# A change to a kernel

A Trainium2 kernel in Tile for eight cores. Each change is traced through the code before it is run; then its result is given, and at the end why.

## The inputs

From the reference program:

~~~python
D_MODEL = 2048
BATCH = 1
SEQ = 256
DEPTH = 1
GRID_W = 64
CTX_LEN = 256
HEAD_DIM = 128
MIX_WIDTH = D_MODEL
ATT_HEADS = MIX_WIDTH // 2 // HEAD_DIM
KV_HEADS = ATT_HEADS // 4
GROUP = ATT_HEADS // KV_HEADS
M_HEADS = (MIX_WIDTH - ATT_HEADS * HEAD_DIM) // HEAD_DIM
ATT_Q_W = ATT_HEADS * HEAD_DIM
KV_W = KV_HEADS * HEAD_DIM
M_W = M_HEADS * HEAD_DIM
N_GATES = 4 * M_HEADS
PROJ_WIDTH = ATT_Q_W + 2 * KV_W + 4 * M_W + N_GATES
SPLIT_POINTS = (ATT_Q_W, ATT_Q_W + KV_W, ATT_Q_W + 2 * KV_W, ATT_Q_W + 2 * KV_W + 2 * M_W,
                ATT_Q_W + 2 * KV_W + 3 * M_W, ATT_Q_W + 2 * KV_W + 4 * M_W)
AXIS_DIM = HEAD_DIM // 2
ROPE_THETA = 10000.0
Q_BLOCK = 128
MLSTM_CHUNK = 64
CONV_K = 5
D_FF = 256 * ((8 * D_MODEL // 3 + 255) // 256)
N_MOD = 9
RMS_EPS = 1e-6
kernel_name = 'hybrid_gqa_mlstm_macaron_dit_layer'
_drawn_inputs = setup_float32
def setup_float32(seed: int = 0) -> dict:
    key = jax.random.key(0)
    ks = jax.random.split(key, 20)
    D = D_MODEL
    nrm = lambda k, shape, scale: jax.random.normal(k, shape, jnp.float32) * scale
    f_bias = jnp.linspace(3.0, 6.0, M_HEADS, dtype=jnp.float32)
    gate_sel = jnp.array([0.0, 1.0, 0.0, 1.0], jnp.float32)
    gate_b = (nrm(ks[16], (DEPTH, 4, M_HEADS), 0.1)
              + gate_sel[None, :, None] * f_bias[None, None, :]).reshape(DEPTH, N_GATES)
    return {
        'x': nrm(ks[0], (BATCH, SEQ, D), 1.0),
        'c': nrm(ks[1], (BATCH, D), 1.0),
        'ctx': nrm(ks[2], (BATCH, CTX_LEN, D), 1.0),
        'c_ctx': nrm(ks[3], (D,), 1.0),
        'w_mod': nrm(ks[4], (DEPTH, D, N_MOD * D), 0.5 * D ** -0.5),
        'b_mod': nrm(ks[5], (DEPTH, N_MOD * D), 0.02),
        'g_norm': 1.0 + nrm(ks[6], (DEPTH, 3, D), 0.02),
        'w_ffn1_up': nrm(ks[7], (DEPTH, D, 2 * D_FF), D ** -0.5),
        'w_ffn1_down': nrm(ks[8], (DEPTH, D_FF, D), D_FF ** -0.5),
        'w_ffn2_up': nrm(ks[9], (DEPTH, D, 2 * D_FF), D ** -0.5),
        'w_ffn2_down': nrm(ks[10], (DEPTH, D_FF, D), D_FF ** -0.5),
        'w_in': nrm(ks[11], (DEPTH, D, PROJ_WIDTH), D ** -0.5),
        'q_gain': 1.0 + nrm(ks[12], (DEPTH, HEAD_DIM), 0.02),
        'k_gain': 1.0 + nrm(ks[13], (DEPTH, HEAD_DIM), 0.02),
        'conv_w': nrm(ks[14], (DEPTH, CONV_K, 2 * M_W), CONV_K ** -0.5),
        'conv_b': nrm(ks[15], (DEPTH, 2 * M_W), 0.02),
        'gate_b': gate_b,
        'm_gain': 1.0 + nrm(ks[17], (DEPTH, M_W), 0.02),
        'w_out': nrm(ks[18], (DEPTH, MIX_WIDTH, D), MIX_WIDTH ** -0.5),
        'g_final': 1.0 + nrm(ks[19], (D,), 0.02),
    }
def setup_float32(seed=0):
    import zlib
    import numpy as np
    out = dict(_drawn_inputs(seed))
    spreads = {}
    factors = {'b_mod': 3.204,
     'g_norm': 8.0,
     'q_gain': 8.0,
     'k_gain': 8.0,
     'conv_b': 64.0,
     'm_gain': 64.0,
     'g_final': 8.395,
     'conv_w': 4.446}
    for name, (base, spread) in spreads.items():
        noise = np.random.default_rng([zlib.crc32(name.encode()), seed]).standard_normal(out[name].shape)
        drawn = base * np.exp(spread * noise) if base else spread * noise
        out[name] = __import__('jax').numpy.asarray(drawn.astype(out[name].dtype))
    for name, factor in factors.items():
        out[name] = (out[name] * factor).astype(out[name].dtype)
    return out
def setup_inputs():
    return {k: jnp.asarray(v).astype(jnp.bfloat16) for k, v in setup_float32(0).items()}
~~~

## The kernel

This version passes the check below. Parts that the changes do not touch are left out, as marked.

~~~python
import math
import numpy as np
import ml_dtypes
import concourse.bass as bass
from concourse import mybir
F32 = mybir.dt.float32
BF = mybir.dt.bfloat16
ALU = mybir.AluOpType
ACT = mybir.ActivationFunctionType
AX = mybir.AxisListType
GROUPS = [list(range(8))]
D = 2048
KT = 16
FF = 704
EPS = 1e-6
HD = 128
LNSC = -0.5 * math.log(128.0)
# ... lines 18 to 49 left out
def kernel(tc, ins, outs):
# ... lines 51 to 58 left out
    with es:
        cp = es.enter_context(tc.sbuf_pool(name="const", bufs=1))
        wp = es.enter_context(tc.sbuf_pool(name="weights", bufs=1))
        xp = es.enter_context(tc.sbuf_pool(name="acts", bufs=1))
        sp = es.enter_context(tc.sbuf_pool(name="scratch", bufs=2))
        ps = es.enter_context(tc.psum_pool(name="ps", bufs=8))
        def bank(shape, dt=F32, name="bank"):
            return ps.tile(shape, dt, name=name, tag="b")
        def after(ins, earlier):
            tc.add_manual_dep(ins.ins, earlier.ins.name, mybir.DependencyInfo(mybir.DependencyClass.Sync, mybir.DependencyReason.DATA), reason="load pacing")
        held = []
# ... lines 70 to 81 left out
        def paced(t, src, depth=3):
            i = load(t, src)
            if len(flying) >= depth:
                after(i, flying[-depth])
            flying.append(i)
# ... lines 87 to 90 left out
        ident = cp.tile([128, 128], BF, name="ident")
# ... lines 92 to 97 left out
        for tt in range(2):
# ... lines 99 to 104 left out
        def load_wmod(ms, slot, ld=load):
            t = t16([128, KT, len(ms), 256], f"wmod{ms[0]}", slot)
            for i, m in enumerate(ms):
                for q in range(4):
                    ld(t[:, q * 4:(q + 1) * 4, i], wmv[:, q * 4:(q + 1) * 4, bass.ds(pid * 256 + m * D, 256)])
            return [t[:, :, i] for i in range(len(ms))]
# ... lines 111 to 131 left out
        for tt in range(2):
# ... lines 133 to 150 left out
        def rsqrt_act(dst, ssq, n, tag):
            p = dst.shape[0]
            nc.scalar.activation(dst, ssq, ACT.Ln, scale=1.0 / n, bias=epsc[0:p])
            nc.scalar.activation(dst, dst, ACT.Exp, scale=-0.5)
# ... lines 155 to 157 left out
        def evac(dst, src):
            evac_flip[0] ^= 1
            if evac_flip[0]:
                nc.scalar.activation(dst, src, ACT.Copy)
            else:
                nc.vector.tensor_copy(dst, src)
        E_ = mybir.EngineType
        region = [None]
        def fixed_order(*more):
            if region[0] is not None:
# ... lines 168 to 171 left out
        csf = cp.tile([128, KT, 2], F32, name="csf")
        nc.scalar.activation(csf[:].rearrange("p k v -> p v k"), craw[:], ACT.Silu)
        cs = cp.tile([128, KT, 2, 2], BF, name="cs")
        nc.vector.tensor_copy(cs[:, :, 0], csf[:])
        nc.vector.tensor_tensor(cs[:, :, 1], csf[:], cs[:, :, 0], op=ALU.subtract)
        pbm = bank([128, 64], BF, "pbm")
        bmT = cp.tile([128, 2, 9], F32, name="bmT")
        for j in range(2):
            nc.tensor.transpose(pbm[:, j * 16:j * 16 + 9], bm[:, j * 128:(j + 1) * 128], ident[0:9, 0:9])
        nc.vector.tensor_copy(bmT[:], pbm[:, 0:32].rearrange("p (j m) -> p j m", j=2)[:, :, 0:9])
        pgn = bank([128, 64], BF, "pgn")
        nc.tensor.transpose(pgn[:, 0:48], gn[:], ident[0:48, 0:48])
        gT = cp.tile([128, 3, 8, 2], F32, name="gT")
        nc.vector.tensor_copy(gT[:].rearrange("p i r j -> p (i r j)"), pgn[:, 0:48])
        def mods_matmul(wts, n, tag):
            pm = bank([128, n, 2, 2, 2], F32, "pm" + tag)
            def run(ms):
                for _ in one_by_one(ms):
                    pass
            def one_by_one(ms):
                for mi in ms:
                    for j in range(2):
                        for k in range(KT):
                            yield nc.tensor.matmul(pm[:, mi, j].rearrange("p a b -> p (a b)"), lhsT=wts[mi][:, k, j * 128:(j + 1) * 128],
                                             rhs=cs[:, k].rearrange("p a b -> p (a b)"), start=(k == 0), stop=(k == KT - 1))
            return pm, run, one_by_one
        def mods_mine(mine, pm, n, m0):
            for mi in range(n):
                nc.vector.tensor_tensor(mine[:, mi], pm[:, mi, :, 0],
                                        bmT[:, :, m0 + mi].unsqueeze(2).to_broadcast([128, 2, 2]), op=ALU.add)
            nc.vector.tensor_tensor(mine[:, 0:n], mine[:, 0:n], pm[:, :, :, 1], op=ALU.add)
# ... lines 203 to 208 left out
        def mods(wts, m0, tag):
            pm, run, _ = mods_matmul(wts, len(wts), tag)
            run(range(len(wts)))
            mine = cp.tile([128, len(wts), 2, 2], F32, name="mine" + tag)
            mods_mine(mine, pm, len(wts), m0)
            return mods_gather(mine, len(wts), tag)
        last_gain = [None]
        def gains_of(ev, ms, mg, i, vs, tag):
            res = {}
            for v in vs:
                G = cp.tile([128, 8, 2], F32, name=f"G{tag}{v}")
                nc.vector.scalar_tensor_tensor(G[:], in0=ev[:, :, mg, :, v], scalar=1.0, in1=gT[:, i], op0=ALU.add, op1=ALU.mult)
# ... lines 221 to 224 left out
        def gate_of(ev, m, v, half, tag):
            g = cp.tile([128, 8, 2], F32, name=f"gate{tag}{v}")
            nc.vector.tensor_scalar(g[:], ev[:, :, m, :, v], 0.5 if half else 1.0, None, op0=ALU.mult)
# ... lines 228 to 232 left out
        def token_norms(v):
            x = xt[v]
            ssq = sp.tile([128, 2], F32, name="ssqx", tag="ssqx")
            for tt in range(2):
                nc.scalar.activation(junk_x, x[:, tt], ACT.Square, accum_out=ssq[:, tt:tt + 1])
            r = sp.tile([128, 2], F32, name="rx", tag="rx")
            def scale():
                rsqrt_cols(r[:], ssq[:], D, "x")
                for tt in range(2):
                    nc.vector.tensor_scalar(x[:, tt], x[:, tt], r[:, tt:tt + 1], None, op0=ALU.mult)
            return scale
        def flip(v, q, tt):
            pt = bank([128, 8, 128], BF, "ptx")
            for kk in range(8):
                k = q * 8 + kk
                nc.tensor.transpose(pt[:, kk, :], xt[v][:, tt, k * 128:(k + 1) * 128], ident[:])
            evac(xn[q][:, :, v * 256 + tt * 128:v * 256 + (tt + 1) * 128], pt[:])
        def modulate(v, ks):
            G, S = gs1[v]
            for k in ks:
                h = xn[k // 8][:, k % 8, v * 256:(v + 1) * 256]
                nc.vector.tensor_scalar(h, h, G[:, k:k + 1], S[:, k:k + 1], op0=ALU.mult, op1=ALU.add)
        token_norms(0)()
        pmA, run_a, _ = mods_matmul(wmod0, 2, "A")
        run_a((0,))
        for q, tt in ((0, 0), (0, 1)):
# ... lines 259 to 261 left out
        mods_mine(mineA, pmA, 2, 0)
        for q, tt in ((1, 0), (1, 1)):
            flip(0, q, tt)
        scale_x1 = token_norms(1)
        warm0 = bank([128, 256], F32, "warm0")
        for _ in range(5):
# ... lines 268 to 273 left out
        for i in (1, 2):
            wu1.append(load_wu("w_ffn1_up", i, range(4), slot=1 + i))
        xown = cp.tile([64, D], BF, name="xown", tag="own")
# ... lines 277 to 279 left out
        small.append(lambda: load(sel[:], tabs["sel_b"][:, :]))
        ident_f = cp.tile([128, 128], F32, name="ident_f")
        small.append(lambda: load(ident_f[:], tabs["ident_f"][:, :]))
        masks = cp.tile([128, 2, 128], BF, name="masks")
        small.append(lambda: load(masks[:].rearrange("p a b -> p (a b)"), tabs["mask_b"][:, :]))
        edir = cp.tile([64, 2, 128], F32, name="edir")
        small.append(lambda: load(edir[:].rearrange("p a b -> p (a b)"), tabs["edir_f"][:, :]))
        rope = cp.tile([128, 2, 2, 128], F32, name="rope", tag="rope")
        small.append(lambda: load(rope[:].rearrange("p t a b -> p t (a b)"), tabs["rope_f"].rearrange("(t p) c -> p t c", p=128)))
        gains = cp.tile([128, 2, 128], BF, name="gains")
        small.append(lambda: load(gains[:, 0], ins["q_gain"][0].partition_broadcast(128)))
        small.append(lambda: load(gains[:, 1], ins["k_gain"][0].partition_broadcast(128)))
        gbr = cp.tile([128, 4], BF, name="gbr")
        for i, g in enumerate((1, 3, 0, 2)):
            small.append(lambda i=i, g=g: load(gbr[:, i:i + 1], ins["gate_b"][0, bass.ds(pid + g * 8, 1)].partition_broadcast(128)))
        cw = cp.tile([13, 128], BF, name="cw")
        small.append(lambda: load(cw[0:5, :], ins["conv_w"][0][:, bass.ds(pid * 128, 128)]))
        small.append(lambda: load(cw[5:10, :], ins["conv_w"][0][:, bass.ds(pid * 128 + 1024, 128)]))
        small.append(lambda: load(cw[10:12, :], ins["conv_b"][0].rearrange("(i c) -> i c", c=1024)[:, bass.ds(pid * 128, 128)]))
        small.append(lambda: load(cw[12:13, :], ins["m_gain"][0:1, bass.ds(pid * 128, 128)]))
        gfr = cp.tile([16, 128], BF, name="gfr")
        small.append(lambda: load(gfr[:], ins["g_final"].rearrange("(k p) -> k p", p=128)))
        wg32 = cp.tile([128, KT, 4, 8], BF, name="wg32")
        win = ins["w_in"][0].rearrange("(k p) c -> p k c", p=128)
        small.append(lambda: load(wg32[:].rearrange("p k g h -> p k (g h)"), win[:, :, 5632:5664]))
        wd1 = load_wd("w_ffn1_down", woven)
        wmod1 = load_wmod([2, 3], 0, woven)
        wmod1 += load_wmod([4], 1, paced)
        wi1 = t16([128, KT, 324], "wi1", 2)
        wi2 = t16([128, KT, 384], "wi2", 3)
        for t, c0, o, n in ((wi1, 132, pid * 64 + 1024, 64), (wi1, 196, pid * 128 + 3584, 128), (wi1, 0, pid * 128, 128),
                            (wi2, 256, pid * 128 + 2560, 128), (wi2, 128, pid * 128 + 1536, 128), (wi2, 0, pid * 128 + 4608, 128)):
            for q in range(4):
                paced(t[:, q * 4:(q + 1) * 4, c0:c0 + n], win[:, q * 4:(q + 1) * 4, bass.ds(o, n)])
        wmod2 = load_wmod([5, 6], 0, paced)
# ... lines 315 to 319 left out
        c40 = cp.tile([128, 1], F32, name="c40")
        nc.gpsimd.memset(c40[:], 40.0)
# ... lines 322 to 324 left out
        gfT = cp.tile([128, KT], F32, name="gfT")
        dg = cp.tile([128, 10, 128], BF, name="dg")
        ropeg = cp.tile([128, 2, 2, 2, 128], F32, name="ropeg")
        def mixer_constants():
# ... lines 329 to 331 left out
            pcw = bank([128, 64], BF, "pcw")
            nc.tensor.transpose(pcw[:, 0:13], cw[:], ident[0:13, 0:13])
            nc.tensor.transpose(pcw[:, 16:32], gfr[:], ident[0:16, 0:16])
            nc.vector.tensor_copy(cwT[:], pcw[:, 0:13])
            nc.vector.tensor_scalar(cb40[:], pcw[:, 10:12], 40.0, None, op0=ALU.add)
            nc.vector.tensor_copy(gfT[:], pcw[:, 16:32])
            for i in range(10):
                nc.vector.tensor_scalar(dg[:, i, :], ident[:], cwT[:, i:i + 1], None, op0=ALU.mult)
            for w in range(2):
                for tt in range(2):
                    nc.gpsimd.tensor_tensor(ropeg[:, w, tt, 0], rope[:, tt, 0], gains[:, w], op=ALU.mult)
                    gsw = gains[:, w].rearrange("p (a s d) -> p a s d", a=2, s=2)
                    for s in range(2):
                        nc.gpsimd.tensor_tensor(
                            ropeg[:, w, tt, 1].rearrange("p (a s d) -> p a s d", a=2, s=2)[:, :, s],
                            rope[:, tt, 1].rearrange("p (a s d) -> p a s d", a=2, s=2)[:, :, s],
                            gsw[:, :, 1 - s], op=ALU.mult)
        def ffn_up(act, wu, rhs, n, name, mid=None, rstd=None, first=0, hooks=None):
            for i, t in list(enumerate(wu))[first:]:
                wr = None
                if i == 2:
                    wr = xp.tile([128, KT, 2, 64], BF, name=name + "rem", tag="rem")
                    for q in range(4):
                        nc.gpsimd.tensor_copy(wr[:, q * 4:(q + 1) * 4], t[:, q * 4:(q + 1) * 4, :, 128:192])
                    if mid is not None:
                        mid()
                nb = 4 if i < 2 else 3
                banks = [bank([128, n], F32, "pu") for _ in range(nb)]
                cuts = [slice(0, 256), slice(256, 512)] if hooks and i == 0 else [slice(0, n)]
                for c in cuts:
                    for k in range(KT):
                        if k == 4 and i == 0 and mid is not None and rstd is not None:
# ... lines 364 to 366 left out
                        for b in range(nb):
                            w = t[:, k, b % 2, (b // 2) * 128:(b // 2 + 1) * 128] if b < 2 or i < 2 else wr[:, k].rearrange("p h c -> p (h c)")
                            nc.tensor.matmul(banks[b][:, c], lhsT=w, rhs=rhs(k)[:, c], start=(k == 0), stop=(k == KT - 1), skip_group_check=len(cuts) > 1)
                for f in range(2):
# ... lines 371 to 373 left out
                    s = sp.tile([128, 512], F32, name="silu_s", tag="silu_s", bufs=2)
                    if rstd is None:
                        nc.scalar.activation(s[0:m, 0:n], pa[0:m, :], ACT.Silu)
                        nc.vector.tensor_tensor(act[0:m, i * 2 + f, :], s[0:m, 0:n], pb, op=ALU.mult)
                        continue
                    w = n - 1
                    sh = sp.tile([128, 2], F32, name="shift", tag="shift")
                    nc.vector.tensor_copy(sh[0:m, 0:1], pa[0:m, w:n])
                    nc.vector.tensor_tensor(s[0:m, 0:w], pa[0:m, 0:w], rstd[0:m], op=ALU.mult)
                    nc.scalar.activation(s[0:m, 0:w], s[0:m, 0:w], ACT.Silu, bias=sh[0:m, 0:1])
                    nc.vector.tensor_copy(sh[0:m, 1:2], pb[:, w:n])
                    u = s[:, w:2 * w]
                    nc.vector.tensor_tensor(u[0:m], pb[:, 0:w], rstd[0:m] if m == 128 else rstd[64:128], op=ALU.mult)
                    nc.vector.scalar_tensor_tensor(act[0:m, i * 2 + f, :], in0=u[0:m], scalar=sh[0:m, 1:2], in1=s[0:m, 0:w], op0=ALU.add, op1=ALU.mult)
# ... lines 388 to 392 left out
        def down_block(part, c, tt, kl):
            b = bank([128, 512], F32, "pd")
            for j, (l, r) in enumerate(kl):
                nc.tensor.matmul(b[:], lhsT=l, rhs=r[:, c * 512:(c + 1) * 512], start=(j == 0), stop=(j == len(kl) - 1))
            evac(part[:, tt], b[:])
        def new_part():
            return sp.tile([128, 2, 512], BF, name="part", tag="part", bufs=4)
# ... lines 400 to 418 left out
        class Own:
            def __init__(self, recv, gate, prev, G, tag, xtag, raw=False):
                self.recv, self.gate, self.prev, self.G, self.tag = recv, gate, prev, G, tag
                self.x = cp.tile([128, KT, 32], F32, name="x" + tag, tag=xtag)
                self.xg = sp.tile([128, KT, 32], BF if raw else F32, name="xg" + tag, tag="hown" if raw else "xg", bufs=1)
                self.sq = sp.tile([128, KT, 32], BF, name="sq" + tag, tag="sq")
            def block(self, c, eng=nc.gpsimd):
                ks = slice(c * 4, c * 4 + 4)
                sm = bank([128, 4, 32], F32, "psum_" + self.tag)
# ... lines 428 to 432 left out
                nc.vector.tensor_tensor(x, sm[:], bc(self.gate[:, ks], 4), op=ALU.mult)
                nc.vector.tensor_tensor(x, x, self.prev[:, ks], op=ALU.add)
                nc.scalar.activation(self.sq[:, ks], x, ACT.Square)
                return eng.tensor_tensor(self.xg[:, ks], x, bc(self.G[:, ks], 4), op=ALU.mult)
            def rstd(self):
                p = bank([128, 32], F32, "pssq")
                for k in range(KT):
                    nc.tensor.matmul(p[:], lhsT=ones_b[:, 0:128], rhs=self.sq[:, k, :], start=(k == 0), stop=(k == KT - 1))
                r = sp.tile([128, 32], F32, name="r" + self.tag, tag="r32")
                rsqrt_act(r[:], p[:], D, self.tag)
                return r
            def half(self, q, r, S, h, eng=nc.vector):
                ks = slice(q * 8, (q + 1) * 8)
                g = self.xg[:, ks]
                eng.tensor_tensor(g, g, r[:].unsqueeze(1).to_broadcast([128, 8, 32]), op=ALU.mult)
                return eng.tensor_tensor(h[:, ks], g, bc(S[:, ks], 8), op=ALU.add)
            def new_h(self):
                return sp.tile([128, KT, 32], BF, name="h" + self.tag, tag="hown", bufs=1)
# ... lines 451 to 454 left out
        pt = bank([128, KT, 64], BF, "pxo")
        for k in range(KT):
            nc.tensor.transpose(pt[:, k, :], xown[:, k * 128:(k + 1) * 128], ident[0:64, 0:64])
        xT = cp.tile([128, KT, 64], BF, name="xT")
# ... lines 459 to 461 left out
        kT = cp.tile([128, 512], BF, name="kT")
# ... lines 463 to 465 left out
        qT = cp.tile([128, 256], BF, name="qT")
# ... lines 467 to 469 left out
        def head_rstd(srcs):
            ssq = sp.tile([128, 2], F32, name="hssq", tag="hssq")
            junk = sp.tile([128, 128], BF, name="hjunk", tag="hjunk")
            n = len(srcs)
            for i, src in enumerate(srcs):
                nc.scalar.activation(junk[:], src, ACT.Square, accum_out=ssq[:, i:i + 1])
            rsqrt_act(ssq[:, 0:n], ssq[:, 0:n], HD, "h")
            return ssq
        def roped(dst, src, r, which, tt):
            t1 = sp.tile([128, 128], F32, name="ro1", tag="ro1")
            t2 = sp.tile([128, 128], F32, name="ro2", tag="ro2")
            nc.vector.scalar_tensor_tensor(t1[:], in0=src, scalar=r, in1=ropeg[:, which, tt, 0], op0=ALU.mult, op1=ALU.mult)
            for s in range(2):
                nc.vector.scalar_tensor_tensor(v4(t2[:])[:, :, s], in0=v4(src)[:, :, 1 - s], scalar=r,
                                               in1=v4(ropeg[:, which, tt, 1])[:, :, s], op0=ALU.mult, op1=ALU.mult)
            nc.gpsimd.tensor_tensor(dst, t1[:], t2[:], op=ALU.add)
        def roped_raw(dst, src, which, tt):
            t1 = sp.tile([128, 128], F32, name="ro1", tag="ro1")
            t2 = sp.tile([128, 128], F32, name="ro2", tag="ro2")
            nc.vector.tensor_tensor(t1[:], src, ropeg[:, which, tt, 0], op=ALU.mult)
            for s in range(2):
                nc.vector.tensor_tensor(v4(t2[:])[:, :, s], v4(src)[:, :, 1 - s], v4(ropeg[:, which, tt, 1])[:, :, s], op=ALU.mult)
            nc.gpsimd.tensor_tensor(dst, t1[:], t2[:], op=ALU.add)
        def conv_in(h, cols, at={}, extra=None):
            pm = bank([128, 256], F32, "pmk")
            for k in range(KT):
                if k in at:
                    at[k]()
                nc.tensor.matmul(pm[:], lhsT=wi2[:, k, cols], rhs=h[:, k], start=(k == 0), stop=(k == KT - 1), skip_group_check=True)
                if extra is not None:
                    some(extra, 4)
            pad = cpads.pop(0)
            nc.scalar.activation(pad[:, 2:258], pm[:], ACT.Copy)
            return pad
        def conv_mm(pad, wi0, i):
            pc = bank([128, 256], F32, "pcv")
            for j in range(5):
                nc.tensor.matmul(pc[:], lhsT=dg[:, wi0 + j, :], rhs=pad[:, j:j + 256], start=(j == 0), stop=(j == 4))
            e = sp.tile([128, 256], F32, name="cexp", tag="f256")
            return pc, e
        def conv_silu(dst, pc, e, i, last=True):
            nc.scalar.activation(e[:], pc[:], ACT.Relu, bias=cb40[:, i:i + 1])
            nc.scalar.activation(e[:], e[:], ACT.Exp, scale=-1.0, bias=c40[:])
            nc.scalar.activation(e[:], e[:], ACT.Ln, bias=1.0)
            nc.scalar.activation(e[:], e[:], ACT.Exp, scale=-1.0)
            if last:
                conv_last(dst, pc, e, i)
        def conv_last(dst, pc, e, i):
            nc.vector.scalar_tensor_tensor(dst, in0=pc[:], scalar=cwT[:, 10 + i:11 + i], in1=e[:], op0=ALU.add, op1=ALU.mult)
# ... lines 519 to 522 left out
        Mr = cp.tile([64, 256], F32, name="Mr")
        nc.gpsimd.memset(Mr[:], 0.0)
# ... lines 525 to 527 left out
        def gate_add(src, tt):
            nc.vector.tensor_tensor(gx[:, tt], src, gbc[:], op=ALU.add)
        def gate_logs_a():
            nc.scalar.activation(gl[:], gx[:, :, 0:2], ACT.Abs)
            nc.scalar.activation(gl[:], gl[:], ACT.Exp, scale=-1.0)
            nc.scalar.activation(gl[:], gl[:], ACT.Ln, bias=1.0)
# ... lines 534 to 536 left out
        def gate_tr():
            pg = bank([128, 256], F32, "pg")
            for tt in range(2):
                nc.tensor.transpose(pg[:, tt * 128:(tt + 1) * 128], gcols[:, tt], ident_f[:])
            return pg
        def gate_rows(pg, t):
            a, cum = arows[t], cums[t]
            nc.vector.tensor_tensor_scan(cum[0:1, :], ones_b[0:1, :], pg[0:1, :], 0.0, op0=ALU.mult, op1=ALU.add)
            nc.vector.tensor_tensor_scan(cum[32:33, ::-1], ones_b[32:33, :], pg[32:33, ::-1], 0.0, op0=ALU.mult, op1=ALU.add)
            nc.vector.tensor_tensor(a[:], pg[64:128, :], cum[:], op=ALU.subtract)
            return a, cum
        def columns(p, row, name):
            for b in range(2):
                nc.tensor.transpose(p[:, b, :], row[:, b * 128:(b + 1) * 128], ident_f[0:64, 0:64])
            return cp.tile([128, 2, 2], F32, name=name)
        def read_columns(p, t):
            nc.vector.tensor_copy(t[:].rearrange("p d b -> p b d"), p[:, :, 0:64:32])
# ... lines 554 to 556 left out
        nmt = cp.tile([64, 1], F32, name="nmt")
        def some(it, n):
            for _ in range(n):
                next(it, None)
        kvm = cp.tile([128, 2, 2, 64], BF, name="kvm")
        kvt = cp.tile([128, 2, 8, 128], BF, name="kvt", tag="own")
# ... lines 563 to 566 left out
        def take_kv(v):
            a = kvall[v].rearrange("p r (t c) -> p t r c", t=2)
            for dst, o in ((kraw, 0), (vall, 4)):
                last = nc.vector.tensor_copy(dst[:, 2 * v:2 * v + 2].rearrange("p t (r c) -> p t r c", r=2), a[:, :, bass.ds(vkv * 2 + o, 2)])
            return last
        def ctx_heads(tt, extra=None, at={}):
            pb = bank([128, 196], F32, "pctx")
            for k in range(KT):
                if k in at:
                    at[k]()
                nc.tensor.matmul(pb[:], lhsT=tview(hc, tt, k), rhs=wi1[:, k, 128:324], start=(k == 0), stop=(k == KT - 1), skip_group_check=True)
                if extra is not None:
# ... lines 579 to 584 left out
        def latent_mm(tt, c, n, extra=None, at={}):
            pb = bank([128, n], F32, "plat")
            for k in range(KT):
                if k in at:
                    at[k]()
                nc.tensor.matmul(pb[:], lhsT=tview(hl, tt, k), rhs=wi1[:, k, c:c + n], start=(k == 0), stop=(k == KT - 1), skip_group_check=True)
                if extra is not None:
                    some(extra, 4)
            return pb
        def latent_values(tt):
            pb = latent_mm(tt, 196, 128)
            nc.scalar.activation(vm[:, 2 + tt, 0:128], pb[:], ACT.Copy)
        E = cp.tile([128, 2, 256], F32, name="E", tag="E")
        Fl = cp.tile([128, 2, 256], F32, name="Fl")
        qE = cp.tile([128, 2, 256], BF, name="qE")
        W = cp.tile([128, 2, 384], BF, name="W")
        Dms = [sp.tile([128, 384], F32, name="Dm", tag="silu_s", bufs=2) for _ in range(2)]
        def decay_logs(d, pB):
            sA, sB = d, 1 - d
            tB = slice(sB * 128, (sB + 1) * 128)
            nc.vector.tensor_scalar(Dms[d][:, 0:256], pB, acol[:, d, sA:sA + 1], 0.0, op0=ALU.add, op1=ALU.min)
            nc.vector.tensor_scalar(Dms[d][:, 256:384], pB[:, tB], acol[:, d, sB:sB + 1], 0.0, op0=ALU.add, op1=ALU.min)
        scale = HD ** -0.5
        mixT = cp.tile([128, 2, 256], BF, name="mixT")
        def scores(tt):
            pa = bank([128, 512], F32, "patt")
            nc.tensor.matmul(pa[:], lhsT=qT[:, tt * 128:(tt + 1) * 128], rhs=kT[:], start=True, stop=True)
            mx = sp.tile([128, 1], F32, name="mx", tag="mx")
            return pa, mx
        def row_max(at, tt):
            pa, mx = at
            nc.vector.tensor_reduce(mx[:], pa[:], axis=AX.X, op=ALU.max)
            nc.vector.tensor_scalar(mx[:], mx[:], qss[:, tt:tt + 1], -1.0, op0=ALU.mult, op1=ALU.mult)
        pbs = []
        qn = [sp.tile([128, 128], BF, name="kn", tag="kn", bufs=6) for _ in range(2)]
        kns = [sp.tile([128, 128], BF, name="kn", tag="kn", bufs=6) for _ in range(4)]
        kss = cp.tile([128, 4], F32, name="kss")
        qss = cp.tile([128, 2], F32, name="qss")
        junk = sp.tile([128, 128], BF, name="hjunk", tag="hjunk")
        def key_norms(v):
            for b in (2 * v, 2 * v + 1):
                nc.scalar.activation(junk[:], kraw[:, b], ACT.Square, accum_out=kss[:, b:b + 1])
            rsqrt_act(kss[:, 2 * v:2 * v + 2], kss[:, 2 * v:2 * v + 2], HD, "k")
        own_l = Own(None, gate_of(evB, 0, 1, True, "f1"), xT[:, :, 32:64], gs2[1][0], "l1", "xb")
        own_c = Own(None, gate_of(evB, 0, 0, True, "f1"), xT[:, :, 0:32], gs2[0][0], "c1", "xa")
        recv_l, recv_c, hl, hc = t8([128, 2, D], "recv_l"), t8([128, 2, D], "recv_c"), t8([128, KT, 256], "hl"), t8([128, KT, 256], "hc")
        own_c.recv, own_l.recv = recv_c, recv_l
        tiles_c, tiles_l = ffn_tiles(act1, wd1, 0), ffn_tiles(act1, wd1, 256)
        mid = ExitStack()
        cc = mid.enter_context(tc.collective(replica_groups=GROUPS, shared_outs=[recv_c[:], recv_l[:], hc[:], hl[:], kvt[:]], sems=14, stream="mid"))
        red_l, red_c = Reduce(cc, recv_l, cc.sems[0:4]), Reduce(cc, recv_c, cc.sems[4:8])
        ag_l, ag_c = Gather(cc, hl, cc.sems[8:10]), Gather(cc, hc, cc.sems[10:12])
# ... lines 637 to 644 stand in the diff
                ag.send(q, h)
            return last
        for c in range(4):
            part = new_part()
            for tt in range(2):
                down_block(part, c, tt, tiles_l(tt))
            red_l.send(c, part)
            if c >= 2:
                summed(red_l, own_l, c - 2)
        part = new_part()
        down_block(part, 0, 0, tiles_c(0))
        summed(red_l, own_l, 2)
        down_block(part, 0, 1, tiles_c(1))
        red_l.wait(3)
        red_c.send(0, part)
        own_l.block(3, nc.vector)
        part = new_part()
        down_block(part, 1, 0, tiles_c(0))
        spread(own_l, 1, ag_l)
        down_block(part, 1, 1, tiles_c(1))
        red_c.send(1, part)
        part = new_part()
        for tt in range(2):
            down_block(part, 2, tt, tiles_c(tt))
        red_c.send(2, part)
        ag_l.wait(0)
        ag_l.wait(1)
        red_c.wait(0)
        part = new_part()
        down_block(part, 3, 0, tiles_c(0))
        own_c.block(0, nc.vector)
        down_block(part, 3, 1, tiles_c(1))
        red_c.send(3, part)
        summed(red_c, own_c, 1)
        mineC = cp.tile([128, 4, 2, 2], F32, name="mineC")
        pbs.append(latent_mm(0, 0, 324, None, {4: lambda: summed(red_c, own_c, 2)}))
        gate_add(pbs[0][:, 128:132], 0)
# ... lines 682 to 695 stand in the diff
        for tt in range(2):
            nc.scalar.activation(junk[:], pbs[tt][:, 0:128], ACT.Square, accum_out=qss[:, tt:tt + 1])
        def silu_stage(which, part):
            for i, (pc, e) in which:
                if part == 0:
                    nc.scalar.activation(e[:], pc[:], ACT.Relu, bias=cb40[:, i:i + 1])
# ... lines 702 to 715 stand in the diff
        mqT = cp.tile([128, 256], BF, name="mqT")
        for st in range(4):
            silu_stage([(1, pcs[0])], st)
# ... lines 719 to 726 stand in the diff
        for tt, pb in enumerate((pb0, pb1)):
            gate_add(pb[:, 0:4], tt)
            last_kv = nc.vector.tensor_copy(kvm[:, 0, tt], pb[:, 4:68])
        gate_logs_a()
        gate_logs_v()
        for tt, pb in enumerate((pb0, pb1)):
            nc.scalar.activation(vm[:, tt, 0:128], pb[:, 68:196], ACT.Copy)
        inc_c = send_kv(cc, 0, cc.sems[13])
# ... lines 735 to 757 stand in the diff
        nc.vector.tensor_tensor(m0[32:33], mt[32:33], cum_c[32:33, 0:1], op=ALU.add)
        rows = cp.tile([64, 2, 256], F32, name="rows")
        nc.vector.tensor_scalar(rows[:, 0], Mr[:], m0[:], -1.0, op0=ALU.max, op1=ALU.mult)
        nc.vector.tensor_scalar(nmt[:], mt[:], -1.0, None, op0=ALU.mult)
        cc.wait_inc(cc.sems[13], inc_c, acquire=[kvall[0]])
        mid.close()
        nc.gpsimd.tensor_tensor(rows[:, 1], rows[:, 0], cum_l[:], op=ALU.subtract)
        nc.gpsimd.tensor_scalar(rows[:, 1], rows[:, 1], 41.0, None, op0=ALU.min)
        held.append(last_kv)
# ... lines 767 to 774 stand in the diff
        pBs = [pB0[:, 0:256], pB1[:]]
        for d in range(2):
# ... lines 777 to 804 stand in the diff
            nc.gpsimd.tensor_tensor(dv, dv, masks[:, d].unsqueeze(1).to_broadcast([128, 2, 128]), op=ALU.mult)
# ... lines 806 to 845 stand in the diff
            nc.tensor.matmul(p[:, d, :], lhsT=c0, rhs=qE[:, d], start=(d == 0), stop=False, skip_group_check=True)
            nc.tensor.matmul(p[:, d, :], lhsT=vs(sA), rhs=W[:, d, 0:256], start=False, stop=False, skip_group_check=True)
            nc.tensor.matmul(p[:, d, tB], lhsT=vs(sB), rhs=W[:, d, 256:384], start=False, stop=True, skip_group_check=True)
        def soft(pa, mx, tt):
            P = sp.tile([128, 512], BF, name="P", tag="silu_s", bufs=2)
            sm_ = sp.tile([128, 1], F32, name="sm_", tag="sm_")
            nc.scalar.activation(P[:], pa[:], ACT.Exp, bias=mx[:], scale=qss[:, tt:tt + 1], accum_out=sm_[:])
            return P, sm_
        pden = bank([128, 2, 256], F32, "pden")
        pnum = bank([128, 2, 256], F32, "pnum")
        den = cp.tile([128, 2, 256], F32, name="den", tag="E")
        for d in range(2):
            mix(pden, d, lambda s: ones_b[:, 0:128], C0[:, d, 128:129].to_broadcast([128, 128]))
        for d in range(2):
            mix(pnum, d, lambda s: vm[:, 2 + s, 0:128], C0[:, d, 0:128])
        trk = bank([128, 2, 128], BF, "trk")
        for b in range(2):
            nc.tensor.transpose(trk[:, b], kns[b][:], ident[:])
# ... lines 864 to 869 stand in the diff
            nc.scalar.activation(den[:, d], pden[:, d], ACT.Abs)
        Ps = [soft(*at0, 0)]
        for d in range(2):
            nc.vector.scalar_tensor_tensor(den[:, d], in0=den[:, d], scalar=1e18, in1=Fl[:, d], op0=ALU.min, op1=ALU.max)
        for f, b in ((ACT.Ln, None), (ACT.Exp, -1.0)):
# ... lines 875 to 880 stand in the diff
            nc.vector.tensor_scalar(P[:], P[:], sm_[:], None, op0=ALU.mult)
        weights(0)
        for d in range(2):
            nc.vector.tensor_tensor(den[:, d], pnum[:, d], den[:, d], op=ALU.mult)
        hs = cp.tile([128, 256], F32, name="hs", tag="wrow")
        nc.vector.tensor_tensor(hs[:], den[:, 0], den[:, 1], op=ALU.add)
        hsq = sp.tile([128, 256], BF, name="hsq", tag="hsq", bufs=1)
        nc.scalar.activation(hsq[:], hs[:], ACT.Square)
        pms = bank([128, 256], F32, "pms")
        ptb = bank([128, 2, 4, 128], BF, "pPT")
        po = bank([128, 2, 128], F32, "po")
        weights(1)
        for kt in range(4):
            nc.tensor.transpose(ptb[:, 0, kt, :], Ps[0][0][:, kt * 128:(kt + 1) * 128], ident[:])
        nc.tensor.matmul(pms[:], lhsT=ones_b[:, 0:128], rhs=hsq[:], start=True, stop=True)
        for kt in range(4):
            nc.tensor.transpose(ptb[:, 1, kt, :], Ps[1][0][:, kt * 128:(kt + 1) * 128], ident[:])
        rm = sp.tile([128, 256], F32, name="rm", tag="f256")
        rsqrt_act(rm[:], pms[:], HD, "m")
        nc.vector.scalar_tensor_tensor(hs[:], in0=gmo[:], scalar=cwT[:, 12:13], in1=hs[:], op0=ALU.mult, op1=ALU.mult)
        PTs = [sp.tile([128, 4, 128], BF, name="PT", tag="sq") for _ in range(2)]
        nc.vector.tensor_copy(PTs[0][:], ptb[:, 0])
        nc.vector.tensor_tensor(mixT[:, 1], hs[:], rm[:], op=ALU.mult)
        nc.scalar.activation(PTs[1][:], ptb[:, 1], ACT.Copy)
        for tt in range(2):
            for kt in range(4):
                nc.tensor.matmul(po[:, tt], lhsT=vall[:, kt, :], rhs=PTs[tt][:, kt, :], start=(kt == 0), stop=(kt == 3))
        nc.vector.tensor_copy(mixT[:, 0], po[:].rearrange("p a b -> p (a b)"))
        wd2 = load_wd("w_ffn2_down", paced)
        evC = mods_gather(mineC, 4, "C")
# ... lines 911 to 914 left out
        pds = {(c, tt): bank([128, 512], F32, "pd") for c in range(3) for tt in range(2)}
        out_mm(pds, 1, (0, 1, 2))
        wu2 = [load_wu("w_ffn2_up", 0, range(4), None, paced, 0)]
# ... lines 918 to 922 left out
        h3 = t8([128, KT, 264], "h3")
# ... lines 924 to 928 left out
        with tc.collective(replica_groups=GROUPS, shared_outs=[recv_m[:], h3[:, :, 0:256], r_all[:]], sems=9, stream="out") as cc:
            red_m = Reduce(cc, recv_m, cc.sems[0:4])
            for c in range(4):
                if c == 3:
                    pds.update({(3, tt): bank([128, 512], F32, "pd") for tt in range(2)})
# ... lines 934 to 941 left out
            warm = bank([128, 512], F32, "warm")
            def busy(n):
                for _ in range(n):
                    nc.tensor.matmul(warm[:], lhsT=ident[:], rhs=wo[:, 0, 0:512], start=True, stop=True)
            for c in range(4):
# ... lines 947 to 950 left out
                incs.append(cc.remote_dma_broadcast_einops(dst[:, ks], own_m.xg[:, ks], remote_sem=cc.sems[4 + c], repeat="R p k t -> S p k R t"))
            held.append(sent)
            wu2.extend(load_wu("w_ffn2_up", i, range(4), None, paced, i) for i in (1, 2))
            for c in range(4):
                cc.wait_inc(cc.sems[4 + c], incs[c], acquire=[h3[:, c * 4:c * 4 + 4, 0:256]])
            def send_rstd():
                r_m = own_m.rstd()
# ... lines 958 to 963 left out
        yo = cp.tile([32, D], BF, name="yo", tag="own")
        fin_r = cp.tile([128, 2, 16], F32, name="fin_r")
        with tc.collective(replica_groups=GROUPS, shared_outs=[recv_f[:], fin[:], fin_r[:]], sems=9, stream="last") as cc:
# ... lines 967 to 971 left out
            def rows_of(c):
                py = bank([32, 4, 128], BF, "py")
                for kk in range(4):
                    nc.tensor.transpose(py[:, kk, :], own_f.xg[:, c * 4 + kk, :], ident[:])
                cols = slice(c * 512, (c + 1) * 512)
                nc.vector.tensor_copy(yo[:, cols], py[:].rearrange("p a b -> p (a b)"))
                return lambda: incs.append(cc.remote_dma_broadcast_einops(fin[:, :, cols], yo[:, cols], remote_sem=cc.sems[4 + c],
                                                                          repeat="R (j a) d -> S (R j) a d", sizes={"j": 16}))
            prr = bank([32, 16], F32, "prr")
            def squares(ks):
                for k in ks:
                    nc.tensor.matmul(prr[:], lhsT=own_f.sq[:, k, :], rhs=ones_b[:, 0:16], start=(k == 0), stop=(k == KT - 1))
            for c in range(4):
                part = new_part()
                if c == 0:
                    bs = [bank([128, 512], F32, "pd") for _ in range(2)]
# ... lines 988 to 1007 left out
            squares(range(12, KT))
            send_rows = rows_of(3)
            rr = sp.tile([32, 16], F32, name="rr", tag="r32")
# ... lines 1011 to 1018 left out
        def scaled(eng, a, cols):
            y = fin[:, a, cols]
            if eng is nc.scalar:
                nc.scalar.activation(y, y, ACT.Copy, scale=fin_r[:, a, 0:1])
            else:
                nc.vector.tensor_scalar(y, y, fin_r[:, a, 0:1], None, op0=ALU.mult)
# ... lines 1025 to 1032 left out
~~~

## The check

Each version is built for the chip and then run in the instruction-level simulator with its race detector on. The run must end, and the outputs must be finite and agree with the reference within bounds. A version can fail by a data race, a semaphore race, a deadlock, NaN or inf, wrong values, a read of memory that it has not written, or a refusal by the build. The simulator fills memory that was never written with NaN and refuses most reads of bytes that still belong to an earlier tile. Tile gives a tile its slot at its first write; tiles of one tag take their slots in the order in which the code first writes them, while other ready work may be reordered; a deadlock over slots is found when the kernel is built. The race detector takes semaphore waits and drains, with what follows from them, as order. Queue order serves between TensorE's matmuls and transposes, except in the row-tile case below; on another engine it does not order a compute instruction's write after an earlier compute instruction's read, whatever the distance. It also counts as data races, when nothing orders them, two engines on one PSUM bank and 32-partition quadrant, reads included; two matmuls from different row tiles of one tiling mode into one bank and quadrant; and two Pool instructions in which different Q7 cores both read or both write the same 16 partitions, the cores being counted from each operand's start partition. A wait on an engine's compute instruction covers its earlier compute instructions. Most reads of SBUF or PSUM bytes last written under another tensor's name are refused, padding included.

## Change 1, to the kernel above

~~~diff
--- before.py
+++ after.py
@@ -637,8 +637,8 @@
         def summed(red, own, c):
             red.wait(c)
             own.block(c, nc.vector)
-        def spread(own, v, ag):
-            r = own.rstd()
+        def spread(own, v, ag, r=None):
+            r = own.rstd() if r is None else r
             h = own.new_h()
             for q in range(2):
                 last = own.half(q, r, gs2[v][1], h)
@@ -682,14 +682,13 @@
         nc.vector.tensor_copy(kvm[:, 1, 0], pbs[0][:, 132:196])
         nc.scalar.activation(vm[:, 2, 0:128], pbs[0][:, 196:324], ACT.Copy)
         roped_raw(qn[0][:], pbs[0][:, 0:128], 0, 0)
-        def spread_c():
-            held.append(spread(own_c, 0, ag_c))
-            gently = lambda t, src: paced(t, src, 2)
-            wmod2.extend(load_wmod([7, 8], 1, gently))
-        pbs.append(latent_mm(1, 0, 324, None, {3: lambda: summed(red_c, own_c, 3), 11: spread_c}))
+        r_c = []
+        pbs.append(latent_mm(1, 0, 324, None, {3: lambda: summed(red_c, own_c, 3), 14: lambda: r_c.append(own_c.rstd())}))
         gate_add(pbs[1][:, 128:132], 1)
         nc.vector.tensor_copy(kvm[:, 1, 1], pbs[1][:, 132:196])
         inc_l = send_kv(cc, 1, cc.sems[12])
+        held.append(spread(own_c, 0, ag_c, r_c[0]))
+        wmod2.extend(load_wmod([7, 8], 1, lambda t, src: paced(t, src, 2)))
         gate_logs_a()
         gate_logs_v()
         nc.scalar.activation(vm[:, 3, 0:128], pbs[1][:, 196:324], ACT.Copy)
@@ -702,14 +701,20 @@
                 else:
                     nc.scalar.activation(e[:], e[:], **(dict(func=ACT.Exp, scale=-1.0, bias=c40[:]), dict(func=ACT.Ln, bias=1.0), dict(func=ACT.Exp, scale=-1.0))[part - 1])
         pads = [conv_in(hl, slice(256, 384))]
+        pg_l = gate_tr()
         pmC, run_c, _ = mods_matmul(wmod2[0:2], 2, "C")
         run_c((0, 1))
-        pg_l = gate_tr()
         pcs = [conv_mm(pads[0], 5, 1)]
         roped_raw(qn[1][:], pbs[1][:, 0:128], 0, 1)
         cc.wait_inc(cc.sems[12], inc_l, acquire=[kvall[1]])
         a_l, cum_l = gate_rows(pg_l, "l")
         take_kv(1)
+        sml = bank([128, 2, 64], F32, "sml")
+        acol = columns(sml, a_l, "acol")
+        nc.vector.tensor_tensor_scan(Mr[0:1, :], a_l[0:1, :], a_l[0:1, :], -3e38, op0=ALU.max, op1=ALU.max)
+        mods_mine(mineC[:, 0:2], pmC, 2, 5)
+        nc.vector.tensor_tensor_scan(Mr[32:33, ::-1], a_l[32:33, ::-1], a_l[32:33, ::-1], -3e38, op0=ALU.max, op1=ALU.max)
+        read_columns(sml, acol)
         key_norms(1)
         rsqrt_act(qss[:], qss[:], HD, "q")
         mkT = cp.tile([128, 256], BF, name="mkT")
@@ -719,8 +724,6 @@
         for tt in range(2):
             roped(kns[2 + tt][:], kraw[:, 2 + tt], kss[:, 2 + tt:3 + tt], 1, tt)
         nc.vector.tensor_scalar(qss[:], qss[:], scale, None, op0=ALU.mult)
-        mods_mine(mineC[:, 0:2], pmC, 2, 5)
-        nc.vector.tensor_tensor_scan(Mr[0:1, :], a_l[0:1, :], a_l[0:1, :], -3e38, op0=ALU.max, op1=ALU.max)
         ag_c.wait(0)
         ag_c.wait(1)
         pb0, pb1 = ctx_heads(0), ctx_heads(1)
@@ -735,23 +738,13 @@
         pg_c = []
         pads.append(conv_in(hl, slice(128, 256), {8: lambda: pg_c.append(gate_tr())}))
         conv_last(mkT[:], *pcs[0], 1)
-        nc.vector.tensor_tensor_scan(Mr[32:33, ::-1], a_l[32:33, ::-1], a_l[32:33, ::-1], -3e38, op0=ALU.max, op1=ALU.max)
         a_c, cum_c = gate_rows(pg_c[0], "c")
         def query_conv():
             pcs.append(conv_mm(pads[1], 0, 0))
             for st in range(4):
                 silu_stage([(0, pcs[1])], st)
         pad_c = conv_in(hc, slice(256, 384), {6: query_conv})
-        sml = bank([128, 2, 64], F32, "sml")
-        acol = columns(sml, a_l, "acol")
-        trq = bank([128, 4, 128], BF, "trq")
-        for b, t in enumerate(qn + kns[2:4]):
-            nc.tensor.transpose(trq[:, b], t[:], ident[:])
-        nc.scalar.activation(qT[:], trq[:, 0:2].rearrange("p a b -> p (a b)"), ACT.Copy)
-        nc.scalar.activation(kT[:, 256:512], trq[:, 2:4].rearrange("p a b -> p (a b)"), ACT.Copy)
         mkTc = cp.tile([128, 256], BF, name="mkTc")
-        pc_c, e_c = conv_mm(pad_c, 5, 1)
-        conv_silu(None, pc_c, e_c, 1, False)
         nc.vector.tensor_reduce(mt[:], a_c[:], axis=AX.X, op=ALU.max)
         nc.vector.tensor_scalar(mt[:], mt[:], 0.0, None, op0=ALU.max)
         nc.vector.tensor_tensor(m0[0:1], mt[0:1], cum_c[0:1, 255:256], op=ALU.add)
@@ -767,8 +760,6 @@
         wo = t8([128, 2, D], "wo")
         for i in range(2):
             paced(wo[:, i], ins["w_out"][0][bass.ds(pid * 128 + i * 1024, 128), :])
-        wrow = cp.tile([64, 256], F32, name="wrow", tag="wrow")
-        nc.scalar.activation(wrow[:], a_c[:], ACT.Exp, bias=nmt[:])
         m0s = cp.tile([128, 2], F32, name="m0s")
         pB0 = bank([128, 260], F32, "pB")
         pB1 = bank([128, 256], F32, "pB")
@@ -777,28 +768,26 @@
             nc.tensor.matmul(pB0[:, 256 + d:257 + d], lhsT=edir[:, d, :], rhs=m0[:], start=True, stop=True)
         for d in range(2):
             nc.tensor.matmul(pBs[d], lhsT=edir[:, d, :], rhs=rows[:, 0], start=True, stop=True)
-        read_columns(sml, acol)
-        conv_last(mqT[:], *pcs[1], 0)
+        pc_c, e_c = conv_mm(pad_c, 5, 1)
+        wrow = cp.tile([64, 256], F32, name="wrow", tag="wrow")
+        nc.scalar.activation(wrow[:], a_c[:], ACT.Exp, bias=nmt[:])
+        trq = bank([128, 4, 128], BF, "trq")
+        for b, t in enumerate(qn + kns[2:4]):
+            nc.tensor.transpose(trq[:, b], t[:], ident[:])
         pS = bank([128, 2, 256], F32, "pS")
         for b in range(2):
             nc.tensor.matmul(pS[:, b, :], lhsT=mkT[:, b * 128:(b + 1) * 128], rhs=mqT[:], start=True, stop=True)
         pF = bank([128, 2, 256], F32, "pF")
         for d in range(2):
             nc.tensor.matmul(pF[:, d], lhsT=edir[:, d, :], rhs=rows[:, 1], start=True, stop=True)
-        pmo = bank([128, 256], F32, "pmo")
-        for k in range(KT):
-            nc.tensor.matmul(pmo[:], lhsT=wi2[:, k, 0:128], rhs=hl[:, k], start=(k == 0), stop=(k == KT - 1))
         smc = bank([128, 2, 64], F32, "smc")
         wgc = columns(smc, wrow, "wgc")
         nc.vector.tensor_scalar(m0s[:], pB0[:, 256:258], LNSC, None, op0=ALU.add)
         decay_logs(0, pBs[0])
         decay_logs(1, pBs[1])
-        conv_last(mkTc[:], pc_c, e_c, 1)
+        conv_last(mqT[:], *pcs[1], 0)
         take_kv(0)
-        read_columns(smc, wgc)
-        pkc = bank([128, 2, 128], BF, "pkc")
-        for tt in range(2):
-            nc.tensor.transpose(pkc[:, tt, :], mkTc[:, tt * 128:(tt + 1) * 128], ident[:])
+        cs_c = [(1, (pc_c, e_c))]
         def decay(d):
             nc.scalar.activation(Dms[d][:], Dms[d][:], ACT.Exp, bias=lnsc[:])
             dv = Dms[d][:].rearrange("p (b s) -> p b s", b=3)[:, d:3:2 - d]
@@ -806,40 +795,46 @@
         def entering(d):
             nc.scalar.activation(E[:, d], pBs[d], ACT.Exp, bias=m0s[:, d:d + 1])
         entering(0)
+        silu_stage(cs_c, 0)
         decay(0)
+        silu_stage(cs_c, 1)
         entering(1)
+        silu_stage(cs_c, 2)
         decay(1)
+        silu_stage(cs_c, 3)
+        nc.scalar.activation(qT[:], trq[:, 0:2].rearrange("p a b -> p (a b)"), ACT.Copy)
+        nc.scalar.activation(kT[:, 256:512], trq[:, 2:4].rearrange("p a b -> p (a b)"), ACT.Copy)
         key_norms(0)
+        nc.vector.tensor_tensor(qE[:, 0], mqT[:], E[:, 0], op=ALU.mult)
         pmD, run_d, _ = mods_matmul(wmod2[2:4], 2, "D")
         run_d((0,))
-        kws = [sp.tile([128, 2, 128], BF, name="kw", tag="kw") for _ in range(2)]
-        nc.vector.tensor_tensor(qE[:, 0], mqT[:], E[:, 0], op=ALU.mult)
-        for d in range(2):
-            for b in range(2):
-                nc.vector.tensor_scalar(kws[d][:, b, :], pkc[:, b, :], wgc[:, d, b:b + 1], None, op0=ALU.mult)
-        nc.vector.tensor_tensor(qE[:, 1], mqT[:], E[:, 1], op=ALU.mult)
         def decayed(d):
             sB = 1 - d
             nc.vector.tensor_tensor(W[:, d, 0:256], Dms[d][:, 0:256], pS[:, d, :], op=ALU.mult)
             nc.vector.tensor_tensor(W[:, d, 256:384], Dms[d][:, 256:384], pS[:, sB, sB * 128:(sB + 1) * 128], op=ALU.mult)
+        read_columns(smc, wgc)
         decayed(0)
+        nc.vector.tensor_tensor(qE[:, 1], mqT[:], E[:, 1], op=ALU.mult)
+        conv_last(mkTc[:], pc_c, e_c, 1)
+        pkc = bank([128, 2, 128], BF, "pkc")
+        for tt in range(2):
+            nc.tensor.transpose(pkc[:, tt, :], mkTc[:, tt * 128:(tt + 1) * 128], ident[:])
+        kws = [sp.tile([128, 2, 128], BF, name="kw", tag="kw") for _ in range(2)]
+        for d in range(2):
+            for b in range(2):
+                nc.vector.tensor_scalar(kws[d][:, b, :], pkc[:, b, :], wgc[:, d, b:b + 1], None, op0=ALU.mult)
+        run_d((1,))
         pC = bank([128, 2, 129], F32, "pC")
         for d in range(2):
             for b in range(2):
                 nc.tensor.matmul(pC[:, d], lhsT=kws[d][:, b, :], rhs=vm[:, b, :], start=(b == 0), stop=(b == 1))
+        decayed(1)
         C0 = cp.tile([128, 2, 129], BF, name="C0")
         nc.vector.tensor_copy(C0[:], pC[:])
-        decayed(1)
         for tt in range(2):
             nc.vector.scalar_tensor_tensor(kns[tt][:], in0=kraw[:, tt], scalar=kss[:, tt:tt + 1], in1=gains[:, 1], op0=ALU.mult, op1=ALU.mult)
-        run_d((1,))
         mods_mine(mineC[:, 2:4], pmD, 2, 7)
         nc.scalar.activation(Fl[:], pF[:], ACT.Exp)
-        gmo = cp.tile([128, 256], F32, name="gmo")
-        nc.scalar.activation(gmo[:], pmo[:], ACT.Relu, bias=c40[:])
-        nc.scalar.activation(gmo[:], gmo[:], ACT.Exp, scale=-1.0, bias=c40[:])
-        nc.scalar.activation(gmo[:], gmo[:], ACT.Ln, bias=1.0)
-        nc.scalar.activation(gmo[:], gmo[:], ACT.Exp, scale=-1.0)
         def mix(p, d, vs, c0):
             sA, sB = d, 1 - d
             tB = slice(sB * 128, (sB + 1) * 128)
@@ -864,6 +859,9 @@
         nc.vector.tensor_copy(kT[:, 0:256], trk[:].rearrange("p a b -> p (a b)"))
         at0 = scores(0)
         at1 = scores(1)
+        pmo = bank([128, 256], F32, "pmo")
+        for k in range(KT):
+            nc.tensor.matmul(pmo[:], lhsT=wi2[:, k, 0:128], rhs=hl[:, k], start=(k == 0), stop=(k == KT - 1))
         row_max(at0, 0)
         row_max(at1, 1)
         for d in range(2):
@@ -875,6 +873,11 @@
             for d in range(2):
                 nc.scalar.activation(den[:, d], den[:, d], f, scale=1.0 if b is None else b)
         Ps.append(soft(*at1, 1))
+        gmo = cp.tile([128, 256], F32, name="gmo")
+        nc.scalar.activation(gmo[:], pmo[:], ACT.Relu, bias=c40[:])
+        nc.scalar.activation(gmo[:], gmo[:], ACT.Exp, scale=-1.0, bias=c40[:])
+        nc.scalar.activation(gmo[:], gmo[:], ACT.Ln, bias=1.0)
+        nc.scalar.activation(gmo[:], gmo[:], ACT.Exp, scale=-1.0)
         def weights(tt):
             P, sm_ = Ps[tt]
             nc.vector.reciprocal(sm_[:], sm_[:])
~~~

### Trace

1. Hunks in order.
- `spread` gains `r=None`.
- `spread_c` goes. `own_c.rstd()` now runs at k=14 of the second `latent_mm`; the spread and `load_wmod([7, 8], 1, ...)` follow `send_kv(cc, 1, ...)`. This touches tags "r32" and "hown", and `ag_c`.
- `gate_tr()` moves ahead of `pmC`. `sml`, `acol`, both `Mr` scans and `mods_mine` on `pmC` move up behind `take_kv(1)`.
- `trq`, its two copies, and `conv_mm(pad_c, 5, 1)` leave the place after `pad_c`.
- `wrow` moves down; `pc_c` and `trq` now stand before `pS`. `conv_last(mqT...)` moves from before `pS` to after `decay_logs`. `pmo` leaves this place.
- `conv_silu` for `pc_c` becomes four `silu_stage(cs_c, ...)` calls among the decays. `conv_last(mkTc...)`, `pkc`, `kws`, `run_d((1,))` and `pC` are reordered.
- `pmo` is placed after `scores(1)`, and `gmo` after the second `soft`.

2. `spread` with `r`. Does `r_c[0]` exist, and is it still in its slot? The lambda under key 14 runs inside `range(KT)`, 16 trips, so it runs once. Before it, key 3 calls `summed(red_c, own_c, 3)`, which completes `own_c.sq[:, 12:16]`; blocks 0, 1 and 2 came earlier. The 16 `pssq` matmuls therefore read written squares. "r32" has the pool's two slots, and no printed line between takes another "r32" tile. This closes on `r_c.append(own_c.rstd())` standing before its use.

3. The moved spread. Its `h` has tag "hown" with one slot; the earlier owner is the h of `own_l`, whose sends were followed by `ag_l.wait(0)` and `ag_l.wait(1)`. `ag_c.wait(0)` and `ag_c.wait(1)` remain after the new send and before `ctx_heads(0)`. The internals of `Gather` and `send_kv` are left out, so the semaphore counts cannot be formed, but every increment and wait printed before is still present once. The `wmod2` load still precedes its reader `run_d`, and `run_c` uses `wmod2[0:2]` only.

4. The early `sml` group. `a_l` comes from `gate_rows(pg_l, "l")`, two lines up. `columns` transposes [64,128] slices of it into `sml[:, b, :]`, [128,64] each, and `read_columns(sml, acol)` comes at the end of the group. `mods_mine(mineC[:, 0:2], pmC, 2, 5)` follows `run_c((0, 1))`. Both `Mr` scans precede `rows[:, 0]`. `acol` is read in `decay_logs`, later. These moves are sound in program order.

5. Bank slots, tag "b", 8 buffers. First writes in the new order run: `pmk`, `pg_l`, `pmC`, `pcv`, `sml`, two `pctx`, `pmk`, `pg_c`, `pmk`, `pcv` (`pcs[1]`), `pB0`, `pB1`, `pcv` (`pc_c`), `trq`, `pS`, `pF`, `smc`, `pmD`, `pkc`, `pC`, `pden`, `pnum`, and so on. Can eight be stuck? At `pmD` in the code's order the banks still to be read are `pc_c`, `trq` (until the `qT` and `kT` copies), `pS`, `pF`, `smc`, and `pB0` and `pB1` until `entering`. That is seven, so `pmD` makes eight. `pkc` then needs one freed: `entering(0)` and `entering(1)` need only `m0s`, `pB0` and `pB1`, and `conv_last(mkTc...)` frees `pc_c` before `pkc` is written. No reader of these waits on `pkc` alone. No cycle shows on the bank counts.

6. `pcs[1]` is appended by `query_conv` at k=6 of `conv_in(hc, ...)`, and its `e` passes four stages there. "f256" has two slots: e of `pcs[0]`, e of `pcs[1]`, then `e_c`. `e_c` waits for `conv_last(mkT[:], *pcs[0], 1)`, which needs nothing later. That closes the tag for these three tiles.

7. `mqT`: who writes it before its first read? `mqT = cp.tile([128, 256], BF, name="mqT")` only declares it. The four-stage loop after that line runs `silu_stage([(1, pcs[0])], st)`, which writes `e`, not `mqT`. `query_conv` likewise writes only its `pcv` bank and `e`, since `conv_mm` writes the bank and `silu_stage` has destinations `e[:]` alone. The sole writer is `conv_last(mqT[:], *pcs[1], 0)`, through `nc.vector.scalar_tensor_tensor(dst, ...)`.

8. The new order around it, read line by line: `pBs` matmuls; `pc_c, e_c = conv_mm(pad_c, 5, 1)`; `wrow`; `trq` transposes; `pS = bank(...)`; for b=0 and b=1, `nc.tensor.matmul(pS[:, b, :], lhsT=mkT[:, b * 128:(b + 1) * 128], rhs=mqT[:], ...)`; `pF`; `smc`; `m0s`; both `decay_logs`; and only then `conv_last(mqT[:], *pcs[1], 0)`. Both trips of the `pS` loop read all 256 columns of `mqT` before any write is traced.

9. Could scheduling put the write first? Dependencies come from the order of accesses as traced: a read followed by a write is write-after-read, so the later `conv_last` waits for the matmuls rather than feeding them. Reordering applies to independent work and cannot turn this pair round.

10. Could an earlier write under the same name cover the bytes? "const" has one buffer, the tile is declared once, and every line from its declaration to `pS` is printed: `roped`, `gate_add`, `gate_logs_a`, `send_kv`, `conv_last(mkT[:]...)`, `gate_rows`, `rows`, the `wo` loads, the edir matmuls. None names `mqT`. Its bytes at that read were never written under its name; the tile has not even received a slot, since that comes with the first write. Had the read reached the array, NaN would enter `pS`, then `W` through `decayed`. The reading itself comes first.

11. `mkT`, by contrast, is written by `conv_last(mkT[:], *pcs[0], 1)` well before `pS`, so only the moving operand is bad.

12. Remaining places. `mkTc` is written after `silu_stage(cs_c, 3)` and before the `pkc` transposes. `wgc` is read into SBUF by `read_columns(smc, wgc)` before `kws`. `qE` uses `mqT` after the write. `run_d((1,))` precedes `mods_mine(mineC[:, 2:4], pmD, 2, 7)`. `qT` and `kT[:, 256:512]` are copied before `scores`. `gmo` is written before the `hs` product that reads it. `pmo` is filled before `gmo`. Operands keep their engines, and no Pool instruction takes a PSUM operand.

13. Weighing. One fault stands: `pS` reads `mqT` ahead of its only writer, on every schedule. The forecast is a refusal as a read of memory that was never written. A lesser possibility is that the builder stops on the tile without a slot, or that NaN is what gets reported; the printed lines do not decide how the report is worded.

Verdict before the run: it reads memory that it has not written, or goes out of bounds (chance of passing: 2 in 100).

### Result

The version read memory that it had not written, or went out of bounds.

~~~text
concourse.bass_interp.WorkerFailure: Worker process crashed during simulation: 1 (exit code 1), 2 (exit code 1), 3 (exit code 1), 4 (exit code 1), 5 (exit code 1), 6 (exit code 1), 7 (exit code 1)
Worker 1 raised RuntimeError: Attempt to read data for sbuf tensor mqT_1513 (id: 147) accessed memory that's uninitialized
(The other workers' errors are in this exception's `raised`, and on stderr.)
~~~

## Trying a fix

Steps 7 to 10 found this fault. Worker 1's message names `mqT_1513` (id 147), the moving operand of both `pS` matmuls; the bare list 1 to 7 only numbers the crashed workers. A repair must put `conv_last(mqT[:], *pcs[1], 0)` ahead of `pS`, and `query_conv` has already prepared its inputs there.

~~~diff
--- before.py
+++ after.py
@@ -775,4 +775,5 @@
         for b, t in enumerate(qn + kns[2:4]):
             nc.tensor.transpose(trq[:, b], t[:], ident[:])
+        conv_last(mqT[:], *pcs[1], 0)
         pS = bank([128, 2, 256], F32, "pS")
         for b in range(2):
@@ -786,5 +787,4 @@
         decay_logs(0, pBs[0])
         decay_logs(1, pBs[1])
-        conv_last(mqT[:], *pcs[1], 0)
         take_kv(0)
         cs_c = [(1, (pc_c, e_c))]
~~~

Both `pS` matmuls now follow the write of all 256 columns of `mqT`. The write needs only `pcs[1]`, its `e` after four stages, and `cwT`, so it closes no cycle, and it frees one bank earlier. `pmD` still makes eight banks, with `pc_c`, `trq`, `pB0` and `pB1` free to drain. What remains is a fault hidden behind this one, likeliest in the delayed spread and its left-out semaphore lines. Chance of passing: 86 in 100.

The patched version passed the check.

The run confirms that writing `mqT` ahead of the `pS` matmuls cures the fault, and the patched version was not run on a chip. The check found no fault behind it; the forecast's worry about the delayed spread was a guess at left-out lines. The forecast's "`pmD` still makes eight banks" is false: in the code's order `pc_c`, `pS`, `pF` and `smc` remain, so it makes five. Only that write's later place is given up.

## Why change 1 failed

The read of memory that was never written, here of `mqT` by the `pS` matmuls, is refused, a failure that the stated check names. The passing kernel before the change was protected by `conv_last(mqT[:], *pcs[1], 0)` standing ahead of `pS`.

A chip's result would be harmed: by the code, `pS` would multiply whatever bytes lay in `mqT`, and `decayed` carries the products into `W`.

The trace in hindsight. The forecast was right, by the real cause. Steps 7 and 8 decided it, and steps 9 and 10 ruled out rescheduling and an earlier write.

Step 5 is false in "At `pmD` in the code's order the banks still to be read are", followed by "That is seven". Both `entering` calls and the `qT` and `kT` copies are traced before `pmD`, so `pB0`, `pB1` and `trq` are done. Four remain, and `pmD` makes five of eight. For the same reason "`pkc` then needs one freed" is false: slots are still free at that point.

The result settles step 13's doubt: the build went through, and the simulator refused the read. Step 3 rested partly on left-out code in `Gather` and `send_kv`; the patched version passed with the delayed spread in place.

To carry over. When a reordering moves the only line that writes a tile, list every reader of that tile and check that the write is still traced before the first one, since a write traced later is ordered behind the read.
